# A change to a kernel

A Trainium2 kernel in Tile. Each change is traced through the code before it is run; then its result is given, and at the end why.

## The inputs

From the reference program:

~~~python
D_MODEL = 1024
BATCH = 1
SEQ = 512
DEPTH = 2
GRID_W = 64
CTX_LEN = 256
NA_HEADS = 8
HEAD_DIM = 64
NA_WIDTH = NA_HEADS * HEAD_DIM
WIN_H = 8
WIN_W = 16
SG_GROUPS = 4
SG_CHUNK = 128
SG_WIDTH = 512
D_FF = 2816
ROPE_THETA = 10000.0
EPS = 1e-6
N_MOD = 9
Q0, K0, V0 = 0, NA_WIDTH, 2 * NA_WIDTH
U0 = 3 * NA_WIDTH
VS0 = U0 + SG_WIDTH
G0 = VS0 + SG_WIDTH
IN_COLS = G0 + 2 * D_MODEL
kernel_name = "hybrid_na_gmlp_macaron_dit"
_drawn_inputs = setup_inputs
def setup_inputs(seed: int = 0) -> dict:
    key = jax.random.key(seed)
    ks = jax.random.split(key, 24)
    f32 = jnp.float32
    nrm = lambda k, shape, s: jax.random.normal(k, shape, f32) * s
    D, L = D_MODEL, DEPTH
    return {
        "x": nrm(ks[0], (BATCH, SEQ, D), 1.0),
        "c": nrm(ks[1], (BATCH, D), 1.0),
        "ctx": nrm(ks[2], (BATCH, CTX_LEN, D), 1.0),
        "c_ctx": nrm(ks[3], (D,), 1.0),
        "w_ada": nrm(ks[4], (L, D, N_MOD * D), 0.5 * D ** -0.5),
        "b_ada": nrm(ks[5], (L, N_MOD * D), 0.02),
        "norm_g": 1.0 + nrm(ks[6], (L, 3, D), 0.02),
        "w_ff1_up": nrm(ks[7], (L, D, 2 * D_FF), D ** -0.5),
        "w_ff1_down": nrm(ks[8], (L, D_FF, D), D_FF ** -0.5),
        "w_in": nrm(ks[9], (L, D, IN_COLS), D ** -0.5),
        "b_gate": nrm(ks[10], (L, 2 * D), 0.02),
        "rpb": nrm(ks[11], (L, NA_HEADS, 2 * WIN_H - 1, 2 * WIN_W - 1), 0.1),
        "ln_v_g": 1.0 + nrm(ks[12], (L, SG_WIDTH), 0.02),
        "ln_v_b": nrm(ks[13], (L, SG_WIDTH), 0.02),
        "w_s": nrm(ks[14], (L, SG_GROUPS, SG_CHUNK, SG_CHUNK), 0.5 * SG_CHUNK ** -0.5),
        "b_s": 1.0 + nrm(ks[15], (L, SG_GROUPS, SG_CHUNK), 0.02),
        "w_pa": nrm(ks[16], (L, NA_WIDTH, D), NA_WIDTH ** -0.5),
        "w_pb": nrm(ks[17], (L, SG_WIDTH, D), SG_WIDTH ** -0.5),
        "w_o": nrm(ks[18], (L, D, D), D ** -0.5),
        "w_ff2_up": nrm(ks[19], (L, D, 2 * D_FF), D ** -0.5),
        "w_ff2_down": nrm(ks[20], (L, D_FF, D), D_FF ** -0.5),
        "final_g": 1.0 + nrm(ks[21], (D,), 0.02),
    }
def setup_inputs(seed=0):
    import zlib
    import numpy as np
    out = dict(_drawn_inputs(seed))
    spreads = {}
    factors = {'ctx': 2.846,
     'norm_g': 7.295,
     'b_gate': 8.0,
     'rpb': 34.573,
     'ln_v_g': 31.945,
     'ln_v_b': 29.703,
     'b_s': 8.0,
     'final_g': 7.608}
    for name, (base, spread) in spreads.items():
        noise = np.random.default_rng([zlib.crc32(name.encode()), seed]).standard_normal(out[name].shape)
        drawn = base * np.exp(spread * noise) if base else spread * noise
        out[name] = __import__('jax').numpy.asarray(drawn.astype(out[name].dtype))
    for name, factor in factors.items():
        out[name] = (out[name] * factor).astype(out[name].dtype)
    return out
~~~

## The kernel

This version passes the check below. Parts that the changes do not touch are left out, as marked.

~~~python
import numpy as np
import concourse.bacc as bacc
import concourse.bass as bass
import concourse.tile as tile
from concourse import mybir
from concourse.bass_utils import run_bass_kernel_spmd
F32 = mybir.dt.float32
F32R = mybir.dt.float32r
AF = mybir.ActivationFunctionType
ALU = mybir.AluOpType
P = 128
D = 1024
KD = D // P
DEPTH = 2
NX = 512
NC = 256
T = NX + NC
# ... lines 18 to 20 left out
HD = 64
WIN_W = 16
F = 2816
NF = F // P
EPS = 1e-6
N_MOD = 9
MAINS = ((0, 4), (4, 4), (8, 4), (12, 4), (16, 4))
LAST = (20, 2)
# ... lines 29 to 35 stand in the diff
ROT = 8
EVERY = (2, 3)
LAG_T = 2
LEAD = 3
# ... lines 40 to 53 stand in the diff
HALVES = ((0, 256), (256, 256))
EVEN = ((0, H), (H, H))
LAT = (0, NX)
BOTH = (CTX, LAT)
C_ADA = 0
C_NORM = DEPTH * N_MOD * KD
C_GATE = C_NORM + DEPTH * 3 * KD
# ... lines 61 to 74 left out
def rope_tables():
    lat, _, _ = token_order()
# ... lines 77 to 109 left out
def layout(inp):
# ... lines 111 to 117 left out
    d["condb"] = np.broadcast_to(cond.T.reshape(2, 1, D), (2, P, D))
# ... lines 119 to 128 left out
    for l in range(DEPTH):
        for n in ("1", "2"):
            u = cols_units(a[f"w_ff{n}_up"][l])
            up.append(np.stack([u[:NF], u[NF:]], 1).reshape(2 * NF, P, D))
# ... lines 133 to 153 left out
    d["bt"] = np.concatenate([bias_layout(a["rpb"][l]) for l in range(DEPTH)], 0)
# ... lines 155 to 158 left out
    d["rope"] = rope_tables().reshape(P, 1024)
# ... lines 160 to 164 left out
class Unit:
    __slots__ = ("src", "n", "split", "raw", "hi", "lo")
    def __init__(self, src, n, split=True):
        self.src, self.n, self.split = src, n, split
        self.raw = self.hi = self.lo = None
    def loads(self):
# ... lines 171 to 187 stand in the diff
        self.at = {id(u): i for i, u in enumerate(units)}
        self.first_load, self.last_step = {}, {}
        for i, (u, _) in enumerate(self.load_of):
            self.first_load.setdefault(id(u), i)
        for i, (u, name) in enumerate(self.step_of):
            self.last_step[id(u), name] = i
        self.loaded = self.done = self.used = 0
        self.raw_live = self.w_live = 0
    def tile(self):
        return self.pool.tile([P, 1024], F32R, tag="wq", bufs=self.n_w, name="wq")
    def split(self, src, hi, lo, eng):
        self.nc.scalar.copy(out=hi, in_=src)
# ... lines 200 to 211 stand in the diff
        }[name]()
# ... lines 213 to 224 stand in the diff
            u.raw[0] = None
            self.raw_live -= 1
# ... lines 227 to 244 stand in the diff
        self.done += 1
        return True
    def next_load(self):
        if self.loaded == len(self.load_of) or self.raw_live >= self.room:
            return False
        u, i = self.load_of[self.loaded]
        raw = self.pool.tile([P, 1024], F32, tag="wraw", bufs=self.n_raw, name="wraw")
        if isinstance(u, Pair):
            self.nc.sync.dma_start(out=raw, in_=u.src[i])
            u.raw.append(raw)
        else:
            self.nc.sync.dma_start(out=raw[:, :u.n], in_=u.src[:, :u.n])
            u.raw = raw
        self.raw_live += 1
        self.loaded += 1
        return True
    def advance(self, most=1):
        while True:
            moved = most > 0 and self.next_step()
            most -= moved
            if not (self.next_load() or moved):
                return
    def until(self, u, name):
        at = self.last_step[id(u), name]
        self.advance(max(0, at + 1 - self.done))
        assert self.done > at, "weights not resident"
    def take(self, units):
        for u in units:
            assert u is self.units[self.used], "weights out of order"
            self.used += 1
            if isinstance(u, Unit):
                if u.split:
                    self.until(u, None)
                else:
                    self.advance(0)
                    assert u.raw is not None, "weights not resident"
    def drop(self, units):
# ... lines 282 to 288 stand in the diff
        self.advance(0)
    def drop_quarter(self, u, name):
        u.q[name] = None
        self.w_live -= 1
class Core:
    def __init__(self, nc, tc, pools, A):
        self.nc, self.tc, self.A = nc, tc, A
        self.const, self.wts, self.big, self.tmp, self.psum, self.dram = pools
        self.region_of, self.pool = None, None
        self.tasks = []
        self.side = []
        self.side2 = []
        self.side3 = []
# ... lines 302 to 307 stand in the diff
    def ps(self, name="ps"):
        return self.psum.tile([P, 512], F32, tag="ps", bufs=8, name=name)
    def sm(self, n, name, bufs=4):
        return self.tmp.tile([P, n], F32, tag=name, bufs=bufs, name=name)
# ... lines 312 to 319 stand in the diff
                cm = self.tc.tile_pool(name=name, bufs=1, reuse_waits="tile")
                self.pool = (cm, cm.__enter__())
            self.region_of = name
        return self.pool and self.pool[1]
    def task(self, units, gen, own=False):
        self.tasks.append((units, gen, own))
# ... lines 326 to 331 stand in the diff
                    next(side[0])
                except StopIteration:
                    side.pop(0)
    def drain(self):
        while self.side or self.side2:
            self.step()
    def later(self, make):
        self.side2.append(make())
        return
# ... lines 341 to 347 stand in the diff
            else:
                self.stream.take(us)
            for n in gen() or ():
                for _ in range(1 if n is None else n):
                    self.step()
                self.stream.advance(0 if self.hold else 1)
            self.stream.drop(us)
        self.drain()
        self.region(None)
    def mm3(self, out, groups, w, xs, first, last):
# ... lines 358 to 360 left out
        for g, (o, n) in enumerate(groups):
            nc.tensor.matmul(out[g][:, :n], lhsT=wh, rhs=xh[:, o:o + n], start=first, stop=False)
            nc.tensor.matmul(out[g][:, :n], lhsT=wh, rhs=xl[:, o:o + n], start=False, stop=False)
        for g, (o, n) in enumerate(groups):
            nc.tensor.matmul(out[g][:, :n], lhsT=wl, rhs=xh[:, o:o + n], start=False, stop=last)
    def block(self, out, groups, unit, ks, xs, every=4):
        n = len(ks)
        for i in range(n):
            w = (unit.hi[:, ks[i]:ks[i] + P], unit.lo[:, ks[i]:ks[i] + P])
            self.mm3(out, groups, w, xs[i], i == 0, i == n - 1)
            if (i + 1) % every == 0 and i + 1 < n:
                yield
    def setup(self):
        nc, A, const = self.nc, self.A, self.const
        self.cond = const.tile([P, 16], F32, name="cond")
        nc.scalar.dma_start(out=self.cond, in_=A["cond"].rearrange("p k c -> p (k c)"))
        eye = const.tile([P, P + 2], F32, name="eye")
        nc.scalar.dma_start(out=eye, in_=A["eye"])
        self.eye, self.sel2 = eye[:, :P], eye[:, P:]
        self.cols = const.tile([P, C_ALL], F32, name="cols")
        nc.scalar.dma_start(out=self.cols, in_=A["cols"])
        self.ones = const.tile([P, P], F32, name="ones")
        nc.vector.memset(self.ones, 1.0)
        self.silu_c = const.tile([P, 16], F32, name="silu_c")
# ... lines 385 to 391 left out
        self.scale1 = const.tile([P, KD], F32, name="scale1")
        nc.vector.tensor_scalar(
            out=self.scale1, in0=self.cols[:, C_ADA + KD:C_ADA + 2 * KD], scalar1=1.0, scalar2=None, op0=ALU.add
# ... lines 395 to 400 left out
        self.mods = [const.tile([P, N_MOD, 2, KD], F32, name=f"mods{l}") for l in range(DEPTH)]
        self.xs = self.dram.tile([KD, P, T], F32, name="xs")
        self.half_gate = const.tile([P, DEPTH * 16], F32, name="half_gate")
    def setup_late(self):
        nc = self.nc
        nc.vector.tensor_scalar(
            out=self.half_gate, in0=self.cols[:, C_GATE:C_GATE + DEPTH * 16], scalar1=0.5, scalar2=None, op0=ALU.mult
        )
    def tables(self):
        nc = self.nc
        pool = self.region("A")
        self.bt = [pool.tile([P, 1024], F32, tag=f"bt{i}", name="bt") for i in range(2)]
        self.rope = pool.tile([P, 1024], F32, name="rope")
        nc.sync.dma_start(out=self.rope, in_=self.A["rope"])
# ... lines 415 to 423 stand in the diff
        for c in range(2):
            self.nc.scalar.activation(out=self.condb[c], in_=self.condb[c], func=AF.Silu)
    def ada_units(self, l, idx):
        nc = self.nc
        m = self.mods[l][:, idx]
        conds = (0,) if l == DEPTH - 1 and idx >= 5 else (0, 1)
        def part(d, unit):
            for c in conds:
                if c:
                    yield
                nc.vector.scalar_tensor_tensor(
                    out=self.products, in0=unit.raw, scalar=1.0, in1=self.condb[c], op0=ALU.mult, op1=ALU.mult,
                    accum_out=m[:, c, d:d + 1],
                )
            self.stream.drop([unit])
            if d == KD - 1:
# ... lines 440 to 446 stand in the diff
        def post():
            b = self.cols[:, C_ADA + (l * N_MOD + idx) * KD:][:, :KD]
            for c in conds:
                nc.vector.tensor_tensor(out=m[:, c], in0=m[:, c], in1=b, op=ALU.add)
            if idx % 3 == 1:
                g = self.cols[:, C_NORM + (l * 3 + idx // 3) * KD:][:, :KD]
                for c in conds:
                    nc.vector.scalar_tensor_tensor(
                        out=m[:, c], in0=m[:, c], scalar=1.0, in1=g, op0=ALU.add, op1=ALU.mult
                    )
            if idx % 3 == 2:
                for c in conds:
                    nc.vector.tensor_scalar(out=m[:, c], in0=m[:, c], scalar1=0.5, scalar2=None, op0=ALU.mult)
        units = [Unit(self.A["ada"][(l * N_MOD + idx - 2) * KD + d], 1024, split=False) for d in range(KD)]
        return [((l, idx), ([u], lambda d=d, u=u: start(d, u), True)) for d, u in enumerate(units)]
    def extras(self, n):
        self.owed += n
        while self.owed >= 1:
            self.owed -= 1
            if self.extra:
                self.task(*self.extra.pop(0)[1])
    def require(self, l, idx):
        while self.extra and self.extra[0][0] <= (l, idx):
            self.task(*self.extra.pop(0)[1])
        def rest():
            while self.side3 and (l, idx) not in self.made:
                self.step()
        self.task([], rest)
    def mod(self, l, idx, d, grp):
        assert (l, idx) in self.made, (l, idx)
        return self.mods[l][:, idx, int(grp[0] >= NX), d:d + 1]
    @staticmethod
    def parts(grp):
        o, n = grp
        cut = min(max(NX - o, 0), n)
        return [(a, m, a - o) for a, m in ((o, cut), (o + cut, n - cut)) if m]
    def square(self, box, d, grp, eng=None, merge=True):
# ... lines 484 to 488 left out
        else:
            eng.tensor_tensor(out=sq, in0=x, in1=x, op=ALU.mult)
# ... lines 491 to 493 left out
        else:
            self.nc.gpsimd.tensor_tensor(out=sums[-1], in0=sums[-1], in1=sq, op=ALU.add)
    def rowsum(self, box, grp):
        n = grp[1]
        ps = self.ps("ss")
        tiles = box.pop(("sq", grp))
        for i, sq in enumerate(tiles):
            j = i % 4
            self.nc.tensor.matmul(
                ps[32 * j:32 * j + 32, :n], lhsT=self.ones[:, :32], rhs=sq, start=i < 4, stop=i + 4 >= len(tiles),
# ... lines 504 to 506 left out
    def rstd(self, box, grp, waits=(1, 1, 1), keep=False):
# ... lines 508 to 510 left out
        for _ in range(waits[0]):
# ... lines 512 to 515 left out
        for _ in range(waits[1]):
# ... lines 517 to 529 left out
        for _ in range(waits[2]):
# ... lines 531 to 542 left out
    def norm(self, l, i, box, h, grp, waits=(1, 1, 1), keep=False):
# ... lines 544 to 550 left out
        for d in range(KD + lag):
            if d < KD:
                us[d] = self.t3("nu")[:, :n]
                for p in self.parts(grp):
                    a, m, at = p
                    nc.vector.scalar_tensor_tensor(
                        out=us[d][:, at:at + m], in0=self.x[d][:, a:a + m], scalar=self.mod(l, 3 * i + 1, d, p),
                        in1=r[:, at:at + m], op0=ALU.mult, op1=ALU.mult,
# ... lines 559 to 564 left out
            if d >= lag:
                e = d - lag
                for p in self.parts(grp):
                    a, m, at = p
                    nc.vector.scalar_tensor_tensor(
                        out=hl[e][:, a:a + m], in0=us[e][:, at:at + m], scalar=self.mod(l, 3 * i, e, p),
                        in1=hh[e][:, a:a + m].bitcast(F32), op0=ALU.add, op1=ALU.subtract,
# ... lines 572 to 576 left out
    def combine(self, h):
        nc = self.nc
        hh, hl = h
        pool = self.region("F")
        tile = lambda name: pool.tile([P, T], F32R, tag="tw", bufs=3 * KQ, name=name)
        sub = lambda out, x, y: nc.vector.tensor_tensor(out=out, in0=x, in1=y, op=ALU.subtract)
        t = self.t = {"t42": [], "t3": [], "t1": []}
        lo, hi = slice(0, H), slice(H, T)
        for k in range(KQ):
            b = []
            for d in (k, k + KQ):
                b.append(self.t3("hb"))
                nc.gpsimd.tensor_tensor(out=b[-1], in0=hh[d].bitcast(F32), in1=hl[d].bitcast(F32), op=ALU.add)
            yield
            u, v = b
            sub(u[:, lo], u[:, hi], u[:, lo])
            sub(u[:, hi], v[:, hi], u[:, hi])
            sub(v[:, hi], v[:, hi], u[:, lo])
            sub(v[:, lo], v[:, lo], v[:, hi])
# ... lines 596 to 599 left out
                t["t3"].append((tile("t3h"), tile("t3l")))
            c = slice((k % 2) * H, (k % 2) * H + H)
            self.parted(u[:, hi], *(x[:, c] for x in t["t3"][-1]))
            t["t1"].append(u)
            yield
    def parted(self, src, hi, lo):
        self.nc.scalar.copy(out=hi, in_=src)
        self.nc.vector.tensor_tensor(out=lo, in0=src, in1=hi.bitcast(F32), op=ALU.subtract)
    def settle(self, h):
        while self.side2:
            self.step()
        for k, u in enumerate(self.t["t1"]):
            self.parted(u[:, :H], h[0][k][:, H:], h[1][k][:, H:])
        self.t["t1"] = None
    def operand(self, h, name, k):
        if name == "t3":
            tiles, o = self.t["t3"][k // 2], (k % 2) * H
        elif name in ("t2", "t4"):
            tiles, o = self.t["t42"][k], H * (name == "t2")
        else:
            row, o = {"b11": (k, 0), "t1": (k, H), "b21": (k + KQ, 0), "b22": (k + KQ, H)}[name]
            tiles = h[0][row], h[1][row]
# ... lines 622 to 627 stand in the diff
            wh, wl = w[:, k * P:(k + 1) * P], w[:, 512 + k * P:512 + (k + 1) * P]
            xh, xl = self.operand(h, other, k)
            nc.tensor.matmul(ps[:, :H], lhsT=wh, rhs=xh, start=first and k == 0, stop=False, skip_group_check=True)
            nc.tensor.matmul(ps[:, :H], lhsT=wh, rhs=xl, start=False, stop=False, skip_group_check=True)
            nc.tensor.matmul(
                ps[:, :H], lhsT=wl, rhs=xh, start=False, stop=last and k == KQ - 1, skip_group_check=True
            )
        self.stream.drop_quarter(pair, name)
    def new_h(self):
        return [self.t3("hh", F32R) for _ in range(KD)], [self.t3("hl", F32R) for _ in range(KD)]
    def split(self, name, src, grps):
        nc = self.nc
        hi = self.t3(name + "h", F32R)
        lo = self.t3(name + "l", F32R)
        o, n = grps[0][0], sum(g[1] for g in grps)
        nc.scalar.copy(out=hi[:, o:o + n], in_=src[:, o:o + n])
        nc.vector.tensor_tensor(
            out=lo[:, o:o + n], in0=src[:, o:o + n], in1=hi[:, o:o + n].bitcast(F32), op=ALU.subtract
        )
        return hi, lo
    def residual(self, l, idx, d, grp, ps):
        for p in self.parts(grp):
            o, n, at = p
            self.nc.vector.scalar_tensor_tensor(
                out=self.x[d][:, o:o + n], in0=ps[:, at:at + n], scalar=self.mod(l, idx, d, p), in1=self.x[d][:, o:o + n],
                op0=ALU.mult, op1=ALU.add,
            )
    def close(self, l, idx, units, xs, groups, box, after):
        ks = len(xs)
        def gen():
            left = list(units)
            self.nc.scalar.activation(out=self.sm(16, "nw")[:, :1], in_=self.ones[:, :1], func=AF.Sqrt)
            for gi, grp in enumerate(groups):
                if gi:
                    after(gi - 1)
                for d in range(KD):
                    ps = self.ps()
                    for k in range(ks):
                        i, c = divmod(d * ks + k, KD)
                        u = units[i]
                        if gi == 0 and u in left:
                            left.remove(u)
                            self.stream.take([u])
                        w = (u.hi[:, c * P:(c + 1) * P], u.lo[:, c * P:(c + 1) * P])
                        self.mm3([ps], [grp], w, xs[k](), k == 0, k == ks - 1)
                        if gi == len(groups) - 1 and c == KD - 1:
                            self.stream.drop([u])
                    self.residual(l, idx, d, grp, ps)
                    self.square(box, d, grp)
                    if gi == len(groups) - 1 and d >= HOLD:
                        self.hold = True
                    yield 2
            after(len(groups) - 1)
        self.task(units, gen, own=True)
    def opening(self, blocks, groups, h, done):
        def gen():
            out = [{} for _ in blocks]
            left = list(blocks)
            for gi, grp in enumerate(groups):
                self.drain_to(1 - gi)
                for o in out:
                    o[grp] = o[groups[0]][:, grp[0]:] if gi and groups == HALVES else self.ps()
                pairs = [(bi, k) for bi in range(len(blocks)) for k in range(KD)]
                pairs.sort(key=(lambda p: p[1]) if gi else (lambda p: (p[0] > 1, p[1])))
                for i, (bi, k) in enumerate(pairs):
                    u = blocks[bi]
                    if u in left:
                        left.remove(u)
                        self.stream.take([u])
                    self.mm3([out[bi][grp]], [grp], (u.hi[:, k * P:(k + 1) * P], u.lo[:, k * P:(k + 1) * P]),
# ... lines 698 to 700 left out
            self.stream.drop(blocks)
            done([[o[g] for g in ((groups[0],) if groups == HALVES else sorted(groups))] for o in out])
        self.task(blocks, gen, own=True)
    def drain_to(self, n):
        while len(self.side) > n:
            self.step()
    def ffn(self, l, f, groups, hbox, hgroups, xgroups, box, after, start=False):
        A = self.A
# ... lines 709 to 715 stand in the diff
        def act(j, out, grps):
            nc = self.nc
            s = self.t3("s")
            for gi, (o, n) in enumerate(grps):
                nc.scalar.activation(out=s[:, o:o + n], in_=out[0][gi][:, :n], func=AF.Silu)
                nc.vector.tensor_tensor(out=s[:, o:o + n], in0=s[:, o:o + n], in1=out[1][gi][:, :n], op=ALU.mult)
            g[j] = self.split("g", s, groups)
        def up_pair(j):
            nc = self.nc
            pair = ups[j][0]
            def gen():
                h = hbox["h"]
                if j == j0:
                    self.settle(h)
                self.stream.take([pair])
                x, y, z = self.ps("px"), self.ps("py"), self.ps("pz")
                c, e, s = self.t3("ce"), self.t3("ce"), self.t3("s")
                left, right = slice(0, H), slice(H, T)
                add = lambda out, p, t: nc.vector.tensor_tensor(out=out, in0=p[:, :H], in1=t, op=ALU.add)
                silu = lambda t: nc.scalar.activation(out=t, in_=t, func=AF.Silu)
                copy = lambda out, p: nc.scalar.copy(out=out, in_=p[:, :H])
                self.seven(pair, "a11", "b11", x, True, False, h)
                copy(c[:, left], x)
# ... lines 739 to 748 stand in the diff
                yield
                self.seven(pair, "s3", "t3", x, False, False, h)
                add(e[:, right], x, e[:, left])
# ... lines 752 to 767 stand in the diff
            def gen(u):
                grps = hgroups if seven and not start else groups
                ps = [self.ps() for _ in grps]
                yield from self.block(ps, grps, u, [k * P for k in range(KD)], list(zip(*hbox["h"])), UP_EVERY)
                out.append(ps)
                if len(out) == 2:
                    act(j, out, grps)
# ... lines 775 to 781 stand in the diff
                outs[1].append(out[2])
            self.opening(ups[0] + ups[1][:1], hgroups, lambda: hbox["h"], done)
        def begin():
            nc = self.nc
            blocks = ups[0] + ups[1][:1]
            held = {}
            def load(d):
                held[d] = [self.t3("ch") for _ in range(3)]
# ... lines 790 to 792 left out
            def raw(d):
                ch = held.pop(d)
# ... lines 795 to 805 left out
            def fin(d):
                ps, t = held.pop(d)
# ... lines 808 to 811 left out
                nc.vector.tensor_scalar(
                    out=self.mods[0][:, 0, :, d], in0=ps[:, 256:258], scalar1=self.cols[:, C_ADA + d:C_ADA + d + 1],
                    scalar2=None, op0=ALU.add,
                )
                nc.vector.tensor_scalar(
                    out=self.mods[0][:, 1, :, d], in0=ps[:, 258:260], scalar1=self.scale1[:, d:d + 1],
                    scalar2=self.cols[:, C_NORM + d:C_NORM + d + 1], op0=ALU.add, op1=ALU.mult,
                )
            def gen():
                stream = self.stream
                load(0)
                stream.room = 1
                stream.advance(0)
                load(1)
                stream.room = 2
                stream.advance(0)
                for d in range(KD):
                    for grp in groups:
                        self.square(box, d, grp, nc.vector if grp == CTX else None, False)
                hbox["h"] = self.new_h()
                norms = [self.norm(0, 0, box, hbox["h"], grp, (0, 1, 1), True) for grp in groups]
                step = lambda: [next(n) for n in norms]
                step()
                step()
                stream.advance(1)
                raw(0)
                stream.advance(1)
                step()
                fin(0)
                step()
                step()
                load(2)
                raw(1)
                stream.advance(1)
                stream.take(blocks)
                out = [[self.ps() for _ in groups] for _ in blocks]
                hh, hl = hbox["h"]
                load(3)
                for k in range(KD):
                    for i, (u, ps) in enumerate(zip(blocks, out)):
                        w = (u.hi[:, k * P:(k + 1) * P], u.lo[:, k * P:(k + 1) * P])
                        self.mm3(ps, groups, w, (hh[k], hl[k]), k == 0, k == KD - 1)
                        if i == 0 and k + 1 < KD:
                            fin(k + 1)
                            step()
                            step()
                    if k + 2 < KD:
                        raw(k + 2)
                    if k + 4 < KD:
                        load(k + 4)
                    elif k + 4 == KD:
                        stream.room = stream.n_raw - 1
                    yield 0
                stream.drop(blocks)
                act(0, out[:2], groups)
# ... lines 867 to 869 left out
                self.conditions()
                self.silu_conditions()
                self.side2.append(self.combine(hbox["h"]))
            self.task(blocks, gen, own=True)
        def down(p):
            if p == 0:
                self.require(l, idx)
            f0, m = MAINS[p]
            for d in range(KD):
                u = Unit(A[f"dm{p}"][base * KD + d], m * P)
                def gen(d=d, u=u):
                    ps = [self.ps() for _ in groups]
                    yield from self.block(ps, groups, u, [k * P for k in range(m)], [g[f0 + k] for k in range(m)], DOWN_EVERY)
                    for gi, grp in enumerate(groups):
                        self.residual(l, idx, d, grp, ps[gi])
# ... lines 885 to 902 stand in the diff
        nc = self.nc
        first = {}
        gain = lambda d: self.cols[:, C_FIN + d:C_FIN + d + 1]
        def slot(d, grp):
            i = d % 3
            if i == 0:
# ... lines 909 to 918 left out
        def scaled(d, grp, r):
            o, n = grp
            nc.vector.scalar_tensor_tensor(
                out=slot(d, grp), in0=self.x[d][:, o:o + n], scalar=gain(d), in1=r, op0=ALU.mult, op1=ALU.mult
            )
            out(d, grp)
        def steps(gi):
            grp = o, n = groups[gi]
# ... lines 927 to 935 left out
            for d in range(AT_END):
                scaled(d, groups[0], first["r"])
            yield
            next(gen)
            for d in range(AT_END, KD):
                scaled(d, groups[0], first["r"])
# ... lines 942 to 946 left out
    def mixing(self, l, hbox, hgroups, xgroups, box, after):
        nc, A = self.nc, self.A
        groups = (LAT, CTX)
        qgroups = groups if l == 0 else (LAT,)
# ... lines 951 to 959 left out
        def rope(kind, g, out, grps):
            even, odd = out
            cos, sin = self.rope[:, :NX], self.rope[:, NX:]
            re, ro = self.t3("re"), self.t3("ro")
            cut = ROT * ROWS
            parts = ((0, NX, 0),) if kind == "k" else ((cut, NX - cut, 0), (0, cut, NX - cut))
# ... lines 966 to 969 left out
            for dst, x0, x1, op in ((re, cos, sin, ALU.subtract), (ro, sin, cos, ALU.add)):
# ... lines 971 to 987 left out
        def qk(kind, g):
# ... lines 989 to 998 left out
            if (kind, g) == ("k", 0):
                third = unit(0)
                def done(out):
# ... lines 1002 to 1016 left out
        def values(g):
            us = [unit(8 + 2 * g + s) for s in range(2)]
            def gen():
                v = st["v"][g] = [self.t3("v", F32R) for _ in range(4)]
                for tc in range(T // P):
                    ps = self.ps()
                    by_token(us, lambda t: t[:, tc * P:(tc + 1) * P], ps, 0)
                    for hh, m in ((0, 2), (2, 2)) if tc % 3 == 1 else ((0, 4),):
                        i, o = divmod(4 * tc + hh, 6)
                        to = v[i][:, o * P:(o + m) * P].rearrange("p (a z b) -> p a z b", z=2, b=HD)
                        src = ps[:, hh * HD:(hh + m) * HD].rearrange("p (a b) -> p a b", b=HD)
# ... lines 1028 to 1034 left out
        def restack(head):
# ... lines 1036 to 1042 left out
            bt = self.bt[head % 2]
# ... lines 1044 to 1060 left out
        def scores(item):
            head, lat, i = item["id"]
            qs, ka, kb = item["stack"]
            bt = self.bt[head % 2]
# ... lines 1065 to 1096 left out
        def turn(item):
# ... lines 1098 to 1103 left out
            src = ps[:, :n].rearrange("p (a b) -> p a b", b=P)
            nc.scalar.copy(out=pt[:, :m, 0], in_=src)
            item["pt"], item["ps"] = pt, src
        def remains(item):
            pt, src = item["pt"], item["ps"]
            m = item["n"] // P
            nc.vector.tensor_tensor(out=pt[:, :m, 1], in0=src, in1=pt[:, :m, 0].bitcast(F32), op=ALU.subtract)
        def weighted(item):
# ... lines 1112 to 1132 left out
            if not lat:
                parts = ((0, P, NX + i * P),)
            elif i == 3:
                parts = ((0, cut, NX - cut), (cut, P - cut, 0))
            else:
                parts = ((0, P, i * P + cut),)
# ... lines 1139 to 1190 left out
        def gating_loads():
            self.wsx = self.pool[1].tile([P, 4, 2, P], F32R, tag="wsx", name="wsx")
            self.off = self.pool[1].tile([P, 512], F32, tag="off", name="off")
# ... lines 1194 to 1197 left out
            ps = self.ps("off")
# ... lines 1199 to 1221 left out
        def vs_half(half):
            us = [unit(16 + 2 * half + s) for s in range(2)]
            def gen():
                tiles = st["vs"][half] = [self.t3("vs") for _ in range(wide // 384 + (wide % 384 > 0))]
# ... lines 1226 to 1237 left out
        def gate(n, vh, vl):
            lng = self.cols[:, C_LNG + l * 4:][:, :4]
            for gp in range(2):
# ... lines 1241 to 1253 left out
                for j in range(2):
# ... lines 1255 to 1260 left out
                    nc.gpsimd.tensor_tensor(out=u, in0=u, in1=s, op=ALU.mult)
        def gating():
# ... lines 1263 to 1278 left out
            nc.gpsimd.tensor_tensor(out=self.off, in0=self.off, in1=bs, op=ALU.add)
# ... lines 1280 to 1286 left out
            nc.vector.tensor_scalar(out=var, in0=var, scalar1=EPS, scalar2=None, op0=ALU.add)
# ... lines 1288 to 1290 left out
            nc.vector.tensor_tensor(out=q, in0=r, in1=r, op=ALU.mult)
            nc.vector.tensor_tensor(out=q, in0=q, in1=var, op=ALU.mult)
            nc.vector.tensor_scalar(out=q, in0=q, scalar1=-0.5, scalar2=1.5, op0=ALU.mult, op1=ALU.add)
            nc.vector.tensor_tensor(out=r, in0=r, in1=q, op=ALU.mult)
            yield
            held = None
            for n in range(n_ch + 1):
                pair = None
                if n < n_ch:
                    t = self.t3("vn")
                    for half in range(2):
                        nc.vector.tensor_scalar(
                            out=t[:, 256 * half:256 * half + 256], in0=part(n, half), scalar1=ag[:, n, 0:1],
                            scalar2=r[:, n:n + 1], op0=ALU.subtract, op1=ALU.mult,
                        )
                    pair = self.split("vn", t, ((0, 512),))
# ... lines 1307 to 1310 left out
                held = pair
            st["vs"].clear()
        def gates(d):
            for s, un in enumerate((unit(20 + d), unit(28 + d))):
                def gen(s=s, un=un):
                    ps = [self.ps() for _ in qgroups]
                    yield from self.block(ps, qgroups, un, ks, list(zip(*h())), EVERY[l])
                    if d == KD - 1 and s:
                        self.drain()
                        h()[0].clear()
                        h()[1].clear()
                        st["ab"] = [self.split("oa", st["oa"].pop(i), ((0, wide),)) for i in range(4)]
                    t = self.t3("ga")
                    b = self.half_gate[:, l * 16 + 8 * s + d:][:, :1]
                    for gi, (o, n) in enumerate(qgroups):
                        nc.scalar.activation(out=t[:, o:o + n], in_=ps[gi][:, :n], func=AF.Tanh, bias=b, scale=0.5)
# ... lines 1327 to 1332 stand in the diff
        def merge(d):
            un = Unit(A["pab"][l * KD + d], 1024)
            def gen():
                m = st["g", 0, d]
                for s in range(2):
                    ps = [self.ps() for _ in qgroups]
                    yield from self.block(ps, qgroups, un, ks[4 * s:4 * s + 4], st["ab"][4 * s:4 * s + 4], 2)
                    t = st.pop(("g", s, d))
                    for gi, (o, n) in enumerate(qgroups):
                        nc.vector.scalar_tensor_tensor(
                            out=t[:, o:o + n], in0=t[:, o:o + n], scalar=1.0, in1=ps[gi][:, :n], op0=ALU.add, op1=ALU.mult
                        )
                    if s:
                        nc.vector.tensor_tensor(out=m[:, :wide], in0=m[:, :wide], in1=t[:, :wide], op=ALU.add)
# ... lines 1347 to 1352 stand in the diff
                if d == 0:
                    self.x = [None] * KD
                for e in ([0, 1] if d == 0 else [d + 1] if d + 1 < KD else []):
                    self.x[e] = self.t3("x")
                    nc.gpsimd.dma_start(out=self.x[e][:, :wide], in_=self.xs[e][:, :wide])
                ps = [self.ps() for _ in qgroups]
# ... lines 1359 to 1363 left out
            self.task([un], gen)
        self.task([], lambda: self.tables())
        qk("k", 0)
        qk("q", 0)
        self.task([], lambda: spill())
        self.task([], lambda: gating_loads())
        values(0)
        self.task([], lambda: self.background(attention()))
# ... lines 1372 to 1374 left out
        self.task([], lambda: gating_setup())
# ... lines 1376 to 1378 left out
        vs_half(1)
        self.task([], lambda: self.background(gating()))
        for d in range(KD):
            gates(d)
        self.task([], lambda: join())
        for d in range(KD):
# ... lines 1385 to 1390 stand in the diff
def program(nc, tc, A):
    from contextlib import ExitStack
    with ExitStack() as es:
        pools = [
            es.enter_context(tc.tile_pool(name="const", bufs=1)),
            es.enter_context(tc.tile_pool(name="wts", bufs=1)),
            es.enter_context(tc.tile_pool(name="big", bufs=1)),
            es.enter_context(tc.tile_pool(name="tmp", bufs=1)),
            es.enter_context(tc.tile_pool(name="psum", bufs=8, space=bass.MemoryType.PSUM)),
# ... lines 1400 to 1407 stand in the diff
            core.extra = [s for l in range(DEPTH) for i in range(2 if l == 0 else 0, N_MOD) for s in core.ada_units(l, i)]
            def then(l, i, groups, sums=False):
                def after(gi):
                    if gi == 0:
                        hbox["h"] = core.new_h()
                    core.background(core.norm(l, i, box, hbox["h"], groups[gi], WAITS[gi]))
                    if gi and sums:
                        core.background(core.later(lambda: core.combine(hbox["h"])))
                return after
            for l in range(DEPTH):
                grps, sgrps = ((LAT, CTX), EVEN) if l == 0 else ((LAT,), HALVES)
                core.ffn(l, 0, (LAT, CTX), hbox, EVEN, BOTH, box, then(l, 1, BOTH), start=l == 0)
                core.mixing(l, hbox, BOTH, sgrps, box, then(l, 2, sgrps, l == 0))
                after = then(1, 0, EVEN, True) if l == 0 else core.finish(HALVES, box)
                core.ffn(l, 1, grps, hbox, sgrps, EVEN if l == 0 else HALVES, box, after)
            core.run()
def launch(d):
    nc = bacc.Bacc("TRN2", target_bir_lowering=False, num_devices=1, dynamic_dma_scratch_size=2048)
    A = {n: nc.dram_tensor(n, a.shape, F32, kind="ExternalInput").ap() for n, a in d.items()}
    A["out"] = nc.dram_tensor("out", (KD, P, NX), F32, kind="ExternalOutput").ap()
# ... lines 1428 to 1430 left out
def kernel(**inputs):
    lat, _, _ = token_order()
# ... lines 1433 to 1436 left out
~~~

## The check

Each version is built for the chip and then run in the instruction-level simulator with its race detector on. The run must end, and the outputs must be finite and agree with the reference within bounds. A version can fail by a data race, a semaphore race, a deadlock, NaN or inf, wrong values, a read of memory that it has not written, or a refusal by the build. The simulator fills memory that was never written with NaN and refuses most reads of bytes that still belong to an earlier tile. Tile gives a tile its slot at its first write; tiles of one tag take their slots in the order in which the code first writes them, while other ready work may be reordered; a deadlock over slots is found when the kernel is built.

## Change 1, to the kernel above

~~~diff
--- before.py
+++ after.py
@@ -29,7 +29,7 @@
 H = T // 2
 KQ = KD // 2
 QUARTERS = ("a11", "a12", "s2", "s1", "s3", "s4", "a22")
-ON_POOL = ("a12", "a22")
+ON_POOL = ("s1", "a22")
 O_LAST = 3
 MASKED = -1e30
 BIG = 3e38
@@ -40,14 +40,15 @@
 FIRST = (2, 1, 2)
 UP_EVERY = 2
 DOWN_EVERY = 2
-EXTRAS = (0.88, 0.7, 0.8, 0)
+EXTRAS = (0.65, 0.65, 0.85, 0)
+MIX_EXTRAS = (1, 0.7)
 QUIET = 5
-START_EXTRAS = 1.05
+START_EXTRAS = 1.2
+STANDARD = (5, 2)
 HOLD = 5
 WAITS_END = (1, 2, 3)
 AT_END = 5
 HOLD_END = 4
-DOWN_SHARE = 0.5
 LAG_W = 4
 WAITS = ((1, 2, 3), (3, 2, 2))
 CTX = (NX, NC)
@@ -171,17 +172,19 @@
         return 1
     def steps(self):
         return (None,) if self.split else ()
+    def tiles(self):
+        return 1 if self.n <= 512 else 2
 class Pair:
-    __slots__ = ("src", "raw", "q", "s3")
+    __slots__ = ("src", "raw", "q", "s3", "begun")
     def __init__(self, src):
-        self.src, self.raw, self.q, self.s3 = src, [], {}, None
+        self.src, self.raw, self.q, self.s3, self.begun = src, [], {}, None, False
     def loads(self):
         return 2
     def steps(self):
         return QUARTERS
 class Stream:
-    def __init__(self, nc, pool, units, n_raw, n_w):
-        self.nc, self.pool, self.units = nc, pool, units
+    def __init__(self, nc, pool, region, units, n_raw, n_w):
+        self.nc, self.pool, self.region, self.units = nc, pool, region, units
         self.n_raw, self.n_w, self.room = n_raw, n_w, n_raw - 1
         self.load_of = [(u, i) for u in units for i in range(u.loads())]
         self.step_of = [(u, name) for u in units for name in u.steps()]
@@ -200,12 +203,10 @@
         eng.tensor_tensor(out=lo, in0=src, in1=hi.bitcast(F32), op=ALU.subtract)
     def quarter(self, u, name):
         nc = self.nc
+        self.begin(u)
         a, b = u.raw
         left = lambda t: t[:, :512]
         right = lambda t: t[:, 512:]
-        add = lambda out, x, y, op: nc.vector.tensor_tensor(out=out, in0=x, in1=y, op=op)
-        if name == "s2":
-            add(left(a), left(b), left(a), ALU.subtract)
         src = {
             "a11": lambda: left(a), "a12": lambda: right(a), "s2": lambda: left(a), "s1": lambda: left(b),
             "s3": lambda: u.s3, "s4": lambda: right(a), "a22": lambda: right(b),
@@ -213,12 +214,9 @@
         w = u.q[name] = self.tile()
         self.split(src, left(w), right(w), nc.gpsimd if name in ON_POOL else nc.vector)
         if name == "a11":
-            u.s3 = self.pool.tile([P, 512], F32, tag="s3", bufs=1, name="s3")
-            add(u.s3, left(a), left(b), ALU.subtract)
-        elif name == "a12":
-            add(left(b), left(b), right(b), ALU.add)
-        elif name == "s1":
-            add(right(a), right(a), left(a), ALU.subtract)
+            self.sum(left(a), left(b), left(a), ALU.subtract)
+        elif name == "s2":
+            self.sum(right(a), right(a), left(a), ALU.subtract)
         elif name == "s3":
             u.s3 = None
         elif name == "s4":
@@ -227,18 +225,32 @@
         elif name == "a22":
             u.raw[1] = None
             self.raw_live -= 1
+            if self.done + 1 < len(self.step_of):
+                n = self.step_of[self.done + 1][0]
+                if isinstance(n, Pair) and len(n.raw) == 2:
+                    self.begin(n)
+    def sum(self, out, x, y, op):
+        self.nc.vector.tensor_tensor(out=out, in0=x, in1=y, op=op)
+    def begin(self, u):
+        if not u.begun:
+            u.begun = True
+            a, b = (t[:, :512] for t in u.raw)
+            u.s3 = self.region("F").tile([P, 512], F32, tag="s3", name="s3")
+            self.sum(u.s3, a, b, ALU.subtract)
+            self.sum(b, b, u.raw[1][:, 512:], ALU.add)
     def next_step(self):
         if self.done == len(self.step_of):
             return False
         u, name = self.step_of[self.done]
-        need = 1 if name else 2
+        need = 1 if name else u.tiles()
         if self.loaded < self.first_load[id(u)] + u.loads() or self.w_live + need > self.n_w:
             return False
         if name:
             self.quarter(u, name)
         else:
-            u.hi, u.lo = self.tile(), self.tile()
-            self.split(u.raw[:, :u.n], u.hi[:, :u.n], u.lo[:, :u.n], self.nc.gpsimd)
+            t = [self.tile() for _ in range(need)]
+            u.hi, u.lo = t[0][:, :u.n], (t[1] if need > 1 else t[0][:, 512:])[:, :u.n]
+            self.split(u.raw[:, :u.n], u.hi, u.lo, self.nc.gpsimd)
             u.raw = None
             self.raw_live -= 1
         self.w_live += need
@@ -282,7 +294,7 @@
         for u in units:
             if u.split:
                 u.hi = u.lo = None
-                self.w_live -= 2
+                self.w_live -= u.tiles()
             else:
                 u.raw = None
                 self.raw_live -= 1
@@ -302,6 +314,7 @@
         self.made = {(0, 0), (0, 1)}
         self.extra = []
         self.owed = 0
+        self.tail = []
         self.hold = False
     def t3(self, name, dt=F32):
         return self.big.tile([P, T], dt, tag="t3", bufs=self.n_t3, name=name)
@@ -312,8 +325,7 @@
     def region(self, name):
         if name != self.region_of:
             if self.pool is not None:
-                assert not self.side3
-                self.condb = self.products = self.bt = self.rope = self.wsx = self.off = None
+                self.bt = self.rope = self.wsx = self.off = None
                 self.pool[0].__exit__(None, None, None)
             self.pool = None
             if name:
@@ -326,6 +338,9 @@
     def background(self, gen):
         self.side.append(gen)
     def step(self):
+        if self.tail:
+            do = self.tail.pop(0)
+            do and do()
         for side in (self.side2, self.side, self.side3):
             if side:
                 try:
@@ -341,7 +356,7 @@
         yield
     def run(self):
         units = [u for us, _, _ in self.tasks for u in us]
-        self.stream = Stream(self.nc, self.wts, units, self.n_raw, self.n_w)
+        self.stream = Stream(self.nc, self.wts, self.region, units, self.n_raw, self.n_w)
         for us, gen, own in self.tasks:
             if own:
                 us = []
@@ -415,9 +430,8 @@
         for bt in self.bt:
             nc.gpsimd.memset(bt[:, 768:], 0.0)
     def conditions(self):
-        pool = self.region("F")
-        self.condb = [pool.tile([P, 1024], F32, tag=f"condb{c}", name="condb") for c in range(2)]
-        self.products = pool.tile([P, 1024], mybir.dt.bfloat16, name="products")
+        self.condb = [self.const.tile([P, 1024], F32, name=f"condb{c}") for c in range(2)]
+        self.products = self.const.tile([P, 1024], mybir.dt.bfloat16, name="products")
         for c in range(2):
             self.nc.sync.dma_start(out=self.condb[c], in_=self.A["condb"][c])
     def silu_conditions(self):
@@ -440,7 +454,6 @@
                 yield
                 post()
                 self.made.add((l, idx))
-            yield
         def start(d, unit):
             self.stream.take([unit])
             self.side3.append(part(d, unit))
@@ -622,6 +635,9 @@
         return tuple(t[:, o:o + H] for t in tiles)
     def seven(self, pair, name, other, ps, first, last, h):
         nc = self.nc
+        while self.stream.loaded < self.stream.first_load[id(pair)] + 2 and self.side3:
+            self.step()
+            self.stream.advance(0)
         self.stream.until(pair, name)
         w = pair.q[name]
         for k in range(KQ):
@@ -709,7 +725,7 @@
         base = l * 2 + f
         idx = 6 * f + 2
         seven = len(groups) > 1
-        j0 = NF if not seven else 3 if start else 2
+        j0 = STANDARD[not start] if seven else NF
         ups = [[Unit(A["up"][(base * NF + j) * 2 + s], 1024) for s in range(2)] if j < j0 else
                [Pair(A["up"][(base * NF + j) * 2:(base * NF + j) * 2 + 2])] for j in range(NF)]
         g = {}
@@ -739,10 +755,10 @@
                 yield
                 self.seven(pair, "a12", "b21", y, True, True, h)
                 add(s[:, left], y, c[:, left])
-                silu(s[:, left])
                 yield
                 self.seven(pair, "s2", "t2", x, False, False, h)
                 copy(c[:, right], x)
+                silu(s[:, left])
                 yield
                 self.seven(pair, "s1", "t1", z, True, False, h)
                 copy(e[:, left], z)
@@ -752,16 +768,17 @@
                 yield
                 self.seven(pair, "s4", "b22", z, False, True, h)
                 add(s[:, right], z, c[:, right])
+                yield
+                self.seven(pair, "a22", "t4", x, False, True, h)
+                nc.vector.tensor_tensor(out=s[:, left], in0=s[:, left], in1=x[:, :H], op=ALU.mult)
                 silu(s[:, right])
-                yield
-                self.seven(pair, "a22", "t4", x, False, True, h)
-                nc.vector.tensor_tensor(out=s[:, right], in0=s[:, right], in1=e[:, right], op=ALU.mult)
-                nc.vector.tensor_tensor(out=s[:, left], in0=s[:, left], in1=x[:, :H], op=ALU.mult)
-                c = e = None
-                g[j] = self.split("g", s, groups)
+                def product():
+                    nc.vector.tensor_tensor(out=s[:, right], in0=s[:, right], in1=e[:, right], op=ALU.mult)
+                def parts():
+                    g[j] = self.split("g", s, groups)
+                self.tail += [None, product, parts]
                 yield
             self.task([pair], gen, own=True)
-            self.extras(2 * (START_EXTRAS if start and j < 6 else EXTRAS[base]))
         outs = [[] for _ in range(NF)]
         def up(j):
             out = outs[j]
@@ -775,7 +792,8 @@
                 yield
             for u in ups[j][1:] if j == 1 else ups[j]:
                 self.task([u], lambda u=u: gen(u))
-                self.extras(START_EXTRAS if start and j < 6 else EXTRAS[base])
+                if start:
+                    self.extras(START_EXTRAS)
         def first():
             def done(out):
                 act(0, out[:2], hgroups if seven else groups)
@@ -885,18 +903,14 @@
                     yield
                 self.task([u], gen)
                 if p < len(MAINS) - 1 or d < QUIET:
-                    self.extras(EXTRAS[base] * DOWN_SHARE)
-        if not start and self.extra:
-            self.task([], lambda: self.conditions())
+                    self.extras(EXTRAS[base])
         j = 0
         for p, (f0, m) in enumerate(MAINS):
             while j <= f0 + m if p < len(MAINS) - 1 else j < NF:
                 (up_pair(j) if j >= j0 else up(j)) if j else begin() if start else first()
-                if j == 0 and not start and self.extra:
-                    self.task([], lambda: self.silu_conditions())
                 j += 1
             down(p)
-        self.require(*((l, 7) if f == 0 else (l + 1, 1)))
+        self.require(*((l, 4) if f == 0 else (l + 1, 1)))
         units = [Unit(A["dl"][base * LAST[1] + k], 1024) for k in range(LAST[1])]
         self.close(l, idx, units, [lambda k=k: g[LAST[0] + k] for k in range(LAST[1])], xgroups, box, after)
     def finish(self, groups, box):
@@ -1327,6 +1341,7 @@
                     st["g", s, d] = t
                     yield
                 self.task([un], gen)
+                self.extras(MIX_EXTRAS[0])
         def join():
             st["ab"] += [self.split("ob", st["u"].pop(i), ((0, wide),)) for i in range(4)]
             st["m"] = {}
@@ -1347,6 +1362,7 @@
                 st["m"][d] = self.split("m", m, ((0, wide),))
                 yield
             self.task([un], gen)
+            self.extras(MIX_EXTRAS[1])
         def project(d):
             un = Unit(A["om"][l * KD + d], (KD - O_LAST) * P)
             def gen():
@@ -1385,6 +1401,7 @@
             merge(d)
         for d in range(KD):
             project(d)
+        self.require(l, 7)
         us = [Unit(A["ol"][l * O_LAST + k], 1024) for k in range(O_LAST)]
         n = KD - O_LAST
         self.close(l, 5, us, [lambda k=k: st["m"][n + k] for k in range(O_LAST)], xgroups, box, after)
@@ -1400,8 +1417,8 @@
             es.enter_context(tc.tile_pool(name="dram", bufs=1, space=bass.MemoryType.DRAM)),
         ]
         core = Core(nc, tc, pools, A)
-        core.n_t3 = 37
-        core.n_raw, core.n_w = 5, 9
+        core.n_t3 = 36
+        core.n_raw, core.n_w = 5, 10
         hbox, box = {}, {}
         with tc.manual_schedule():
             core.setup()
~~~

### Trace

1. Hunks in order.
- `ON_POOL`: the s1 residual subtract moves to GpSimd, a12 goes to Vector.
- Constants: ada pacing, and `STANDARD = (5, 2)` (index of the first seven-product pair).
- `Unit.tiles`, `Pair.begun`, and `Stream` gets `region`.
- `quarter`, `begin`, `sum`: in-place updates of raw `a`, `b` reordered; `s3` moves from `wts` to region "F".
- `next_step`, `drop`: units with n <= 512 share one `wq` tile.
- `region`: loses the side3 assertion. `tail`: deferred work run by `step`.
- `conditions`: condb and products go to `const`, loaded once. `part`: one trailing `yield` fewer.
- `seven`: new stepping loop. `up_pair`: silu moved, product and split deferred.
- `extras`, `require`: repaced. `n_t3` 37 to 36, `n_w` 9 to 10.

2. Quarter algebra. Write a=(a11,a12), b=(a21,a22). `begin`: s3=a11-a21, left(b)=a21+a22=s1. Step a11 splits left(a), then `self.sum(left(a), left(b), left(a), ALU.subtract)` gives s1-a11=s2. a12 splits right(a), still raw. s2 splits left(a), then right(a)=a12-s2=s4. s1 splits left(b), s3 the separate tile, s4 right(a), a22 right(b), never altered. These are the old values. GpSimd operands here are SBUF fp32, legal.

3. Early `begin(n)` at a22: `self.done` still indexes a22, so `done + 1` is the next unit's first step. `len(n.raw) == 2` says both DMAs were issued, and Tile orders the reads behind them. The single `s3` slot was last read in the previous pair's "s3" step, two steps earlier. No cycle.

4. Does `region("F")` inside the stream tear down "A" while attention uses it? A pair follows mixing only at l=0 (at l=1, f=1 has one group, hence no pairs). Ahead of pair 2 stand the three `ol` units and four standard units, 2 tiles each. With unit `ol`2 live plus four ups, w_live=10, full. So a11 of pair 2 cannot step before the close is nearly over. bt, rope and wsx were finished at `self.drain()` in the last gate. From "F", `tables` switches to "A" after all pairs of that ffn. Closed.

5. Shared tile: a `dm` unit has n=512, so hi is columns 0:512 and lo is 512:1024. The block reads `ks[i]:ks[i]+P` up to 512 in each. `om` has 640 columns, hence two tiles. `w_live` adds `need` and drops `u.tiles()`, the same number.

6. up_pair values. s left = y + c left, silu after s2, times x after a22. s right = z + c right, silu, and `product` multiplies by e right. The a22 multiply touches only the left half. `parts` runs two steps after `product` is queued behind `None`: None at the pair's last yield, product at the next pair's first, parts at its second. Who reads g[j]? down(0) follows j=0..4 and reads g[0..3]. A middle trip, down(1), follows j=8 and reads g[4..7]. down(4) follows j=21 and reads g[16..19]. g[20], g[21] are read in the close, after eight down tasks. Where `j0` is 2, g[3] was made during pair 4. Closed.

7. Slots of t3, at most 36. Worst place is pair 21: x 8, h 16, g16..g19 8, s20, c21, s21, then g20 hi and lo: 37 in written order. Does this deadlock? g20 lo needs one slot. Rows 0..3 of h (8 tiles) are last read by `self.seven(pair, "s1", "t1", ...)` of pair 21. That TensorE work needs s2 and s1 quarters (up to ten live, split ahead), not g20 or later t3 tiles; the Scalar copies write c21, which already has its slot. TensorE can therefore proceed and release h slots before g20 lo is written. e21 comes after. The old order at pair 21 needed 36 (24 + 10 + c + s) and e came after the s1 reads. So this closes only if the allocator lets TensorE run past the blocked write, which the stated reordering of other ready work allows. A residual risk remains.

8. Ada pacing. Each part but that of `d == KD - 1` now takes two `next` calls with two conds. Start: 7 up units at 1.2 = 8.4, so 8 units, exactly idx 2 needed by `require` at down(0). Downs with extras: 32+5=37, times 0.65 = 24.05, total 32 against 24 needed for (0,4). Mixing: 16 + 5.6, total 54 against 48 for (0,7). ffn(0,1): require adds 2 for (0,8), downs bring 80 against 72 for (1,1), and exactly (1,2). ffn(1,0): 37*0.85 gives 111 against 96; mixing finishes 128. No large burst in `require`.
A down task gives 2 steps; 0.85 units want 1.7. Backlog of raw tiles stays small, so "weights not resident" is not met on this count. The end of `start` is partly unseen. The loop in `seven` drains side3 if ada tiles keep a pair from loading, and ends when side3 is empty.

9. `mod` asserts: norm 1 uses idx 3, 4 and (l,4) is required; the mixing close uses 5 and norm 2 uses 6, 7 with `self.require(l, 7)` before it. Closed. condb is written by DMA and silu'd once in `begin`, before any later ada task; products is scratch, written whole by each instruction.

10. Space with F open. Old: t3 37*3072=113664, wts 14*4096+2048=59392, F 36864+10240=47104, sum 220160. New: 110592 + 61440 + 38912 + const 10240 = 221184, growth 1024. Partition 229376 less 2048 scratch is about 227,200, leaving about 6,000 for the rest of const (about 4000 bytes visible) and tmp, whose size is partly unseen. With "A" open the growth is 9216, but the visible A tiles are 18432, well under F. The total cannot be formed.

11. PSUM: x, y, z keep their own tiles; a12 in y is closed and read by the add; s2 continues x after the copy of x, ordered by Tile. No new bank sharing.

12. Weighing: values, readers and required modulation all close. The riskiest new access is the deferred first write of g20 lo with 36 slots, relieved by the last h reads in the s1 product. Next is space, with 1 KiB of growth. The forecast is a pass, with a slot deadlock as the likeliest failure.

Verdict before the run: it passes the check (chance of passing: 77 in 100).

### Result

The version deadlocked.

~~~text
DeadlockException: Deadlock detected!
Tile gl_1036 (needed by I-1038, InstTensorTensor from kernel.py::660) is waiting for a slot of tag 't3' of pool 'big' (bufs=36); all of that tag's slots are held by gh_1035, gh_641, gh_739, gh_906, gl_642, gl_740, gl_907, hb_670, hb_743, hb_805, hb_860, hh_158, hh_159, hh_160, hh_161, hh_162, hh_163, hh_164, hh_165, hl_166, hl_167, hl_168, hl_169, hl_170, hl_171, hl_172, hl_173, s_1030, x_100, x_102, x_104, x_90, x_92, x_94, x_96, x_98.
Tile wraw_1126 (needed by I-1127, InstDMACopy from kernel.py::268) is waiting for a slot of tag 'wraw' (without tag= or offset=, a tile's tag is its name) of pool 'wts' (bufs=5); all of that tag's slots are held by wraw_1004, wraw_1072, wraw_791, wraw_871, wraw_944.
If the tiles on a line above must be live at the same time, raise bufs= for their tag or give some of them another tag.
  line 1450, in kernel: got = np.asarray(launch(layout(inputs))).reshape(D, NX)
  line 1445, in launch: with tile.TileContext(nc) as tc:
~~~

## Trying a fix

The first line puts 36 `t3` tiles in the way of `gl_1036`: 8 `x`, 8 `hh`, 8 `hl`, 4 `hb`, 4 `gh`, 3 `gl` and `s_1030`. This is g[3] of the `start` ffn. `begin` queues `combine`, whose four `hb` tiles in `t["t1"]` live until `settle`, called by pair `j0`. `STANDARD = (5, 2)` moves `j0` from 3 to 5, so 24 + 4 + 6 + 3 = 37 tiles must coexist at g[3]; `n_t3 = 36` cannot hold them, and even 37 would fail at g[4] with 39. `wraw_1126` on the second line likely waits behind that block. `settle` overwrites the right half of rows 0..3 of `h`, so it cannot precede the standard units. A repair can start `combine` later: at pair `j0`, after down(0) has released g[0..3]. Only `begin` queues it so far ahead of pair `j0`.

~~~diff
--- before.py
+++ after.py
@@ -743,4 +743,6 @@
                 h = hbox["h"]
                 if j == j0:
+                    if start:
+                        self.side2.append(self.combine(h))
                     self.settle(h)
                 self.stream.take([pair])
@@ -888,5 +890,4 @@
                 self.conditions()
                 self.silu_conditions()
-                self.side2.append(self.combine(hbox["h"]))
             self.task(blocks, gen, own=True)
         def down(p):
~~~

Without `hb` tiles, g[4] peaks at 24 + 8 + 3 = 35. At pair 5 the live set is 24 + 2, and `combine` adds at most five. `settle` already steps `side2` until empty, and `h` is unchanged before it, so values stay the same. No space is added. Two risks remain: pair 21 still counts 37 in written order and needs the s1 product to free `h` rows, and later phases or the SBUF total may hide a second fault. Chance of passing: 62 in 100.

The patched version deadlocked.

~~~text
DeadlockException: Deadlock detected!
Tile qs_6800 (needed by I-6803, InstTensorCopy from kernel.py::1064) is waiting for a slot of tag 't3' of pool 'big' (bufs=36); all of that tag's slots are held by hh_4996, hh_4997, hh_4998, hh_4999, hh_5000, hh_5001, hh_5002, hh_5003, hl_5004, hl_5005, hl_5006, hl_5007, hl_5008, hl_5009, hl_5010, hl_5011, ka_6439, kb_6440, oa_5922, oa_6535, qs_6438, re_5860, re_6224, ro_5861, ro_6225, rs_6676, rs_6681, v_5469, v_5470, v_5471, v_5472, v_6558, v_6559, v_6560, vs_6197, vs_6198.
If the tiles on a line above must be live at the same time, raise bufs= for their tag or give some of them another tag.
  line 1451, in kernel: got = np.asarray(launch(layout(inputs))).reshape(D, NX)
  line 1446, in launch: with tile.TileContext(nc) as tc:
~~~

### A second try, on top of the first

The run shows the first fault gone: the first ffn now schedules, pair 21 included, and a fault it hid shows inside mixing. The message lists 36 `t3` tiles: 16 `hh` and `hl`, 7 `v`, 2 `vs`, 4 `re` and `ro`, 2 `oa`, 2 `rs`, and `qs_6438`, `ka_6439`, `kb_6440`. The next head's `qs_6800` is the 37th. `h` must stay for the gates, and change 1 alters no `t3` tile there. The line `core.n_t3 = 36` removed the slot that the passing kernel had. A repair can supply 37 slots, or seek a shorter life in attention code that is not printed; the count is the place tried here. The slot costs 3072 bytes per partition in space already 1024 up. Returning `n_w` to 9 gives back 4096 and balances both exactly.

~~~diff
--- before.py
+++ after.py
@@ -1419,6 +1419,6 @@
         ]
         core = Core(nc, tc, pools, A)
-        core.n_t3 = 36
-        core.n_raw, core.n_w = 5, 10
+        core.n_t3 = 37
+        core.n_raw, core.n_w = 5, 9
         hbox, box = {}, {}
         with tc.manual_schedule():
~~~

Attention gets back its 37 slots. With "F" open the total is 113664 + 57344 + 38912 + 10240 = 220160, the passing kernel's figure; with "A" open it is 8192 higher than before. Pair 21's 37 tiles in written order now fit too. Nine `wq` slots still hold three open units and a pair's seven quarters. The risk left is raw-tile pacing of the ada units or a race in an unseen part. Chance of passing: 70 in 100.

The patched version passed the check.

The run confirms that a later `combine` and 37 `t3` slots cure both deadlocks; it was not run on a chip. The patch gives up the overlap of `combine` with the `start` standard units and the change's `n_t3` and `n_w` values. Whether `n_w` = 9 was needed is untested. "three open units and a pair's seven quarters" cannot be held together: 6+7 = 13, against 9. "The next head's" rests on left-out lines of `restack`, a guess.

## Why change 1 failed

The case turns on one rule, stated by the check and its messages: a tile's first write waits for a free slot of its tag. Slots therefore have to cover every tile whose last use comes later in an order that cannot change.

Before the change, `j0` = 3 let `settle` release the `t1` tiles after `up` units 0 to 2, with 36 live at g[2] against 37 slots. In mixing the 37th slot itself was the protection, and the same rule decides there.

On a chip. The build stops while the instructions are being ordered, so no program exists and nothing reaches a chip.

The trace in hindsight. Step 7 went wrong with "Worst place is pair 21". It counted the last pair, not the start ffn between `combine` and `settle`, where four `t1` tiles live as well, and not attention in mixing. Step 1 had read `STANDARD` as the first seven-product index, but no step asked what moving it from 3 to 5 keeps alive.

Step 6 had already established that `down(0)`, the reader of g[0..3], follows j=4, so half of the count was on the page.

Step 7's own tally of 37 at pair 21 was excused by reordering, and the first try bears that out: with 36 slots the build got past it and stopped only in mixing. Step 12 still repeated that place as the riskiest access. For mixing, left-out lines hide much of the count; lowering `n_t3` there needed a tally that the trace did not attempt.

To carry over. When a change delays the point that releases a set of tiles (here `j0`, where `settle` drops `t1`), count the tag's live tiles at every iteration before that point, including each split's source and both results. When it lowers `bufs`, count them in every phase that uses the tag.
